# A change to a kernel

A Trainium2 kernel in raw Bass for eight cores. Each change is traced through the code before it is run; then its result is given, and at the end why.

## The inputs

From the reference program:

~~~python
D_MODEL = 1024
BATCH = 8
SEQ = 4096
DEPTH = 1
N_HEADS = 8
HEAD_DIM = 64
D_ATTN = N_HEADS * HEAD_DIM
BLOCK = 256
TOPK = 3
Q_CHUNK = 32
NUM_BUCKETS = 32
MAX_DISTANCE = 128
D_RNN = D_MODEL
RNN_BLOCKS = 16
RNN_BLOCK_DIM = D_RNN // RNN_BLOCKS
CONV_WIDTH = 4
LRU_C = 8.0
D_FF = 4 * D_MODEL
EPS = 1e-6
IN_SPLITS = (D_ATTN, D_ATTN, D_ATTN, D_RNN, D_RNN, D_MODEL, D_MODEL)
D_IN = sum(IN_SPLITS)
kernel_name = "hybrid_moba_rglru_gated_block"
def setup_inputs(seed: int = 0) -> dict:
    key = jax.random.key(seed)
    ks = jax.random.split(key, 20)
    L, D = DEPTH, D_MODEL
    nrm = lambda k, shape, s: jax.random.normal(k, shape, jnp.float32) * s
    u = jax.random.uniform(ks[13], (L, D_RNN), jnp.float32, minval=0.9, maxval=0.999)
    sa = u ** (1.0 / LRU_C)
    lam = jnp.log(sa) - jnp.log1p(-sa)
    return {
        "x": nrm(ks[0], (BATCH, SEQ, D), 1.0),
        "norm1_w": 1.0 + nrm(ks[1], (L, D), 0.02),
        "w_in": nrm(ks[2], (L, D, D_IN), D ** -0.5),
        "b_gate": nrm(ks[3], (L, 2, D), 0.1),
        "q_norm_w": 1.0 + nrm(ks[4], (L, HEAD_DIM), 0.02),
        "k_norm_w": 1.0 + nrm(ks[5], (L, HEAD_DIM), 0.02),
        "rel_bias": nrm(ks[6], (NUM_BUCKETS, N_HEADS), 0.2),
        "conv_w": nrm(ks[7], (L, CONV_WIDTH, D_RNN), CONV_WIDTH ** -0.5),
        "conv_b": nrm(ks[8], (L, D_RNN), 0.02),
        "w_rg_a": nrm(ks[9], (L, RNN_BLOCKS, RNN_BLOCK_DIM, RNN_BLOCK_DIM), RNN_BLOCK_DIM ** -0.5),
        "b_rg_a": nrm(ks[10], (L, D_RNN), 0.1),
        "w_rg_i": nrm(ks[11], (L, RNN_BLOCKS, RNN_BLOCK_DIM, RNN_BLOCK_DIM), RNN_BLOCK_DIM ** -0.5),
        "b_rg_i": nrm(ks[12], (L, D_RNN), 0.1),
        "lru_lambda": lam,
        "w_proj_attn": nrm(ks[14], (L, D_ATTN, D), D_ATTN ** -0.5),
        "w_proj_rnn": nrm(ks[15], (L, D_RNN, D), D_RNN ** -0.5),
        "w_out": nrm(ks[16], (L, D, D), D ** -0.5),
        "norm2_w": 1.0 + nrm(ks[17], (L, D), 0.02),
        "w_ff1": nrm(ks[18], (L, D, D_FF), D ** -0.5),
        "w_ff2": nrm(ks[19], (L, D_FF, D), D_FF ** -0.5),
    }
~~~

## The kernel

This version passes the check below. Parts that the changes do not touch are left out, as marked.

~~~python
import math
import heapq
import contextlib
import numpy as np
import ml_dtypes
import concourse.bass as bass
import concourse.mybir as mybir
from concourse.bass_utils import run_bass_kernel_spmd
F32 = mybir.dt.float32
BF16 = mybir.dt.bfloat16
AF = mybir.ActivationFunctionType
ALU = mybir.AluOpType
AX = mybir.AxisListType
S, D, NH, DH = 4096, 1024, 8, 64
DFF = 4096
NT, CH, NCH, TPC = 32, 512, 8, 4
NB = 16
EPS = 1e-6
NEG = -30000.0
NCORES = 8
class Op:
    __slots__ = ("eng", "fn", "reads", "writes", "dsem", "cost", "lat", "nbytes", "fam", "prio", "nowaw", "tag", "extra", "rate")
class Prog:
    ENGS = ("sync", "scalar", "vector", "gpsimd", "tensor")
    HOP = 120.0
    HOPT = 350.0
    CALM = (60000.0, 330000.0)
    SLACK = 6000.0
    SHARE = {"sync": 0.25, "gpsimd": 0.75}
    FAMS = {"exp": (0,), "tanh": (0, 1), "gelu": (1,), "sqrt": (2,), "ln": (3,), "expln": (3,)}
    def __init__(self):
        self.ops = []
        self.regions = {}
        self.serial = 0
        self.bias = 0.0
        self.latest = {}
    def region(self, name, lo, hi):
        self.serial += 1
        self.regions[name] = (lo, hi, self.serial)
    def add(self, eng, fn, reads=(), writes=(), dsem=None, cost=100.0, lat=0.0, nbytes=0, fam=None, nowaw=False, tag="", extra=(), rate=320.0):
        o = Op()
        o.rate = rate
        o.extra = extra
        o.eng, o.fn, o.reads, o.writes, o.dsem = eng, fn, tuple(reads), tuple(writes), dsem
        o.cost, o.lat, o.nbytes, o.fam, o.nowaw, o.tag = cost, lat, nbytes, fam, nowaw, tag
        o.prio = len(self.ops) + self.bias
        self.ops.append(o)
        for k in o.writes:
            self.latest[k] = len(self.ops) - 1
        return len(self.ops) - 1
    def after(self, *keys):
        return tuple(self.latest[k] for k in keys)
# ... lines 53 to 205 left out
    WGAP = 700.0
# ... lines 207 to 248 left out
    def emit(self, nc, final_keys, filler=None):
# ... lines 250 to 256 left out
        def skip(j, i):
            return ops[j].eng == "tensor" and ops[i].eng == "tensor"
# ... lines 259 to 313 left out
        sems = {s: stack.enter_context(nc.semaphore(s.replace(":", "_"))) for s in names}
# ... lines 315 to 318 left out
        def run(ename, h):
            for i in order[ename]:
                for s, v in waits[i]:
                    h.wait_ge(sems[s], v)
                ins = ops[i].fn(h)
                if sig[i] is not None:
                    ins.then_inc(sems[sig[i][0]], 16 if ops[i].dsem is not None else 1)
            if ename == "sync":
                for s, v in fw.items():
                    h.wait_ge(sems[s], v)
# ... lines 329 to 331 left out
                def _(e):
                    run("sync", e)
                @block.scalar
                def _(e):
                    run("scalar", e)
                @block.vector
                def _(e):
                    run("vector", e)
                @block.gpsimd
                def _(e):
                    run("gpsimd", e)
                @block.tensor
                def _(e):
                    run("tensor", e)
def _t5_bucket(n):
    n = np.maximum(n, 0)
    nf = np.maximum(n, 1).astype(np.float32)
    large = 16 + (np.log(nf / np.float32(16)) / np.float32(math.log(8.0)) * np.float32(16)).astype(np.int32)
    large = np.minimum(large, 31)
    return np.where(n < 16, n, large)
def _host_consts():
    c = {}
    c["c_identb"] = np.eye(128, dtype=np.float32).astype(ml_dtypes.bfloat16)
    G = np.zeros((33, 384), np.float32)
# ... lines 356 to 370 left out
def build_nc():
    nc = bass.Bass("TRN2", target_bir_lowering=False)
    def dt_in(name, shape, dt=F32):
        return nc.dram_tensor(name, list(shape), dt, kind="ExternalInput").ap()
    def scr(name, shape, dt):
        return nc.dram_tensor(name, list(shape), dt, kind="Internal").ap()
# ... lines 377 to 394 left out
    outT_d = nc.dram_tensor("outT", [D, S], F32, kind="ExternalOutput").ap()
    scr_w = scr("scr_w", [NH, 384], BF16)
    bt_s = scr("bt_s", [128, NH * 256], BF16)
    VW = 260
# ... lines 399 to 408 left out
    P = Prog()
    root = contextlib.ExitStack()
    st = [root]
    cur = [0]
    peak = [0]
    def fsize(ap):
        n_ = 1
        for d_ in ap.shape[1:]:
            n_ *= d_
        return n_
    def alloc(name, shape, dtype):
        h = st[-1].enter_context(nc.sbuf_tensor("s_" + name, [128] + list(shape), dtype, align_bytes=64))
        esz = 4 if dtype == F32 else 2
        n_ = esz
        for s_ in shape:
            n_ *= s_
        lo = (cur[0] + 63) // 64 * 64
        cur[0] = lo + n_
        peak[0] = max(peak[0], cur[0])
        P.region(name, lo, lo + n_)
        full = (slice(None),) * (len(shape) + 1)
        return h[full]
    with root:
        banks = [root.enter_context(nc.psum_tensor("bank%d" % i, [128, 512], F32)) for i in range(8)]
        bankf = [b[:, :] for b in banks]
        bankb = [b[:, :].bitcast(BF16) for b in banks]
        def op(eng, meth, reads, writes, tag="", cost=None, **kw):
            lat = 0.0
            fam = None
            if eng == "tensor":
                nmov = fsize(kw["rhs"]) if "rhs" in kw else 128
                c_ = max(nmov / 2.4 + 2.6, 28.0)
                if "rhs" in kw and kw["rhs"].dtype == F32:
                    c_ *= 4
                lat = 170.0
            else:
                ref = kw.get("out", kw.get("ap", kw.get("in_")))
                nel = fsize(ref)
                src = kw.get("in_", kw.get("in0", None))
                ps = any(r[0] == "B" and len(r) == 2 for r in reads)
                if eng == "scalar":
                    nel = max(nel, fsize(src))
                    c_ = (nel + (172 if ps else 224)) / 1.2 + 10.0
                    for p_ in ("scale", "bias"):
                        if p_ in kw and not isinstance(kw[p_], (int, float)):
                            c_ += 90.0
                    lat = 90.0
                elif eng == "vector":
                    if meth == "tensor_reduce":
                        nel = fsize(src)
                    r_ = 1.0
                    if meth in ("tensor_copy", "tensor_scalar", "memset"):
                        if src is not None and src.dtype == BF16 and ref.dtype == BF16:
                            r_ = 0.5
                        elif not ps:
                            r_ = 0.5
                    if meth == "tensor_tensor_scan":
                        r_ = 2.1
                    if meth == "reciprocal":
                        r_ = 6.0
                    c_ = nel * r_ / 0.96 + (150.0 if ps else 130.0)
                    if meth == "scalar_tensor_tensor":
                        c_ += 50.0
                else:
                    c_ = nel * (1.8 if meth == "tensor_tensor" else 1.4) + 150.0
                    if kw.get("op", None) == ALU.pow:
                        c_ = nel * 170.0 + 400.0
                if eng == "scalar" and "func" in kw:
                    fam = {AF.Exp: "exp", AF.Tanh: "tanh", AF.Ln: "ln", AF.Sqrt: "sqrt", AF.Gelu_apprx_tanh: "gelu"}.get(kw["func"])
                    fam = kw.pop("fam", fam)
            if cost is not None:
                c_ = cost
            return P.add(eng, lambda e, m=meth, kw=kw: getattr(e, m)(**kw), reads, writes, cost=c_, lat=lat, fam=fam, tag=tag or (writes[0] if writes else ""))
        def dma(q, out, in_, dsem, reads, writes, nowaw=False, extra=(), rate=320.0):
            esz = 4 if in_.dtype == F32 else 2
            nb = esz * in_.shape[0] * fsize(in_)
            return P.add(q, lambda e: e.dma_start(out=out, in_=in_), reads, writes, dsem=dsem,
                         cost=(1000.0 if q == "gpsimd" else 350.0), nbytes=nb, nowaw=nowaw, tag="dma:" + dsem, extra=extra, rate=(280.0 if q == "gpsimd" else rate))
        identb = alloc("identb", [128], BF16)
        pvec = alloc("pvec", [8, 11], F32)
        nwc = alloc("nwc", [8], F32)
# ... lines 490 to 496 left out
        onesf = alloc("onesf", [128], F32)
        BT = alloc("BT", [NH, 256], BF16)
# ... lines 499 to 501 left out
        st.pop().close()
        cur[0] = base2
        st.append(contextlib.ExitStack())
        wx = [alloc("wx%d" % p, [8, 256], BF16) for p in range(4)]
# ... lines 506 to 509 left out
        NR = 4
        xr = [alloc("xr%d" % i, [CH + 3], F32) for i in range(8)]
        endX = cur[0]
        st.append(contextlib.ExitStack())
        qc0 = alloc("qc0", [NH, CH], BF16)
        kc0 = alloc("kc0", [4, CH], BF16)
        vst2 = alloc("vst2", [NH, VW], BF16)
        vc0 = alloc("vc0", [NH, VW], BF16)
        NPA = 4
        PTa = [alloc("PTa%d" % i, [CH], BF16) for i in range(NPA)]
        otma = alloc("otma", [4, 512], BF16)
        oTa = alloc("oTa", [4, CH], BF16)
        rcpa = alloc("rcpa", [4], F32)
        tabx = alloc("tabx", [NH], F32)
        Gs = alloc("Gs", [384], F32)
        wrow = alloc("wrow", [384], BF16)
        Js = alloc("Js", [128], BF16)
        hk2 = alloc("hk2", [NH, 256], BF16)
        hTe = [alloc("hTe%d" % i, [8, 128], BF16) for i in range(2)]
        endA0 = cur[0]
        st.pop().close()
        cur[0] = endX
        RNAMES = (("cv", CH, F32), ("cvb", CH, BF16), ("rr", CH, F32), ("ii", CH, F32), ("aa", CH, F32), ("gq", CH, F32))
        cv, cvb, rr, ii, aa, gq = [[alloc("%s%d" % (nm, i), [n_], d_) for i in range(NR)] for nm, n_, d_ in RNAMES]
        endR = cur[0]
        assert endA0 <= endR
        NHB = 3
        hTb = [None] * 3
        for i in range(2):
            hTb[i] = alloc("hTb%d" % i, [TPC, 8, 128], BF16)
        NORN = 16
        baseB = baseO = cur[0]
        st.append(contextlib.ExitStack())
        wqkv = [alloc("wqkv%d" % j, [8, 512], BF16) for j in range(3)]
        NXS, NHT = 4, 6
        xs = [alloc("xs%d" % i, [D], F32) for i in range(NXS)]
        hb = [alloc("hb%d" % i, [D], BF16) for i in range(2)]
        junk = alloc("junk", [D], BF16)
        nw = alloc("nw", [D], F32)
        sq = [alloc("sq%d" % i, [512], F32) for i in range(2)]
# ... lines 550 to 552 left out
        kst = [alloc("kstr%d" % i, [4, 256], BF16) for i in range(2)]
        vst = alloc("vst", [NH, VW], BF16)
        stat = alloc("stat", [4], F32)
        mhalf = alloc("mhalf", [16], F32)
# ... lines 557 to 559 left out
        hT = [alloc("hT%d" % i, [8, 128], BF16) for i in range(NHT)]
        pA_peak = cur[0]
        orn, wga, wgr, wpr = [], [], [], []
        tok_tiles = x_d.rearrange("(n p) d -> n p d", p=128)
        def load_x(t, extra=()):
            dma("sync", xs[t % NXS], tok_tiles[t], "x%d" % (t % NXS), [], ["xs%d" % (t % NXS)], extra=extra)
        NE = 8
        kmeans = []
        def hslot(t):
            i = t if t < NE else (t - NE) % NHT
            return (hT[i], "hT%d" % i) if i < NHT else (hTe[i - NHT], "hTe%d" % (i - NHT))
# ... lines 571 to 574 left out
        WORD = (2, 0, 1)
        def load_w(j):
            for i in range(2):
                g = (2 * j + i) % 4
                dma("sync", stg[g], wqkv_d[WORD[j]].rearrange("p (a b) -> p a b", a=8)[:, 4 * i:4 * i + 4, :], "stg%d" % g, [], ["stg%d" % g])
        def cast_w(j):
            for i in range(2):
                g = (2 * j + i) % 4
                w_ = WORD[j]
                op(("gpsimd" if j else "vector", "scalar")[i], ("tensor_copy", "copy")[i], ["stg%d" % g], ["wqkv%d:%d" % (w_, i)], out=wqkv[w_][:, 4 * i:4 * i + 4, :], in_=stg[g])
# ... lines 585 to 599 left out
        def bias_table(late):
            op("vector", "memset", [], ["tabx"], ap=tabx[32:33, :], constant=NEG)
            dma("sync", tabx[0:32, :], relb_d, "c1a", [], ["tabx"], extra=late)
            dma("sync", Gs[0:33, :], cG_d, "c1b", [], ["Gs"], extra=late)
            dma("sync", Js, cJ_d, "c1c", [], ["Js"], extra=late)
        def bias_table1():
            b = tbank()
            op("tensor", "matmul", ["tabx", "Gs"], ["B%d" % b], out=bankf[b][0:8, 0:384], lhsT=tabx[0:33, :], rhs=Gs[0:33, :], start=True, stop=True)
            op("vector", "tensor_copy", ["B%d" % b], ["wrow"], out=wrow[0:8, :], in_=bankf[b][0:8, 0:384])
            dma("sync", scr_w, wrow[0:8, :], "c2", ["wrow"], ["scr_w"])
            dma("sync", hk2, bass.AP(scr_w.tensor, 0, [[1, 128], [384, NH], [1, 256]]), "c3", ["scr_w"], ["hk2"])
        def bias_table2(g):
            b = rbank()
            op("tensor", "matmul", ["hk2", "Js"], ["B%d" % b], out=bankf[b], lhsT=Js, rhs=hk2[:, 2 * g:2 * g + 2, :].rearrange("p a b -> p (a b)"), start=True, stop=True)
            op("vector", "tensor_copy", ["B%d" % b], ["BT"], out=BT[:, 2 * g:2 * g + 2, :], in_=bankf[b].rearrange("p (a b) -> p a b", a=2, b=256))
        def ring(banks_):
            box = [0]
            def take():
                b = banks_[box[0] % len(banks_)]
                box[0] += 1
                return b
            return take
# ... lines 622 to 652 left out
        def HST(t):
            h_, hk = hslot(t)
            dma("sync", h_s[t], h_, "st_" + hk, [hk], ["h_s%d" % t], extra=P.after("wqkv0:1") if t < NE else ())
        def FEmm(t, j):
            h_, hk = hslot(t)
            b = ebank() if t < NE else abank0()
            for dt_ in range(8):
                op("tensor", "matmul", [hk, "wqkv%d:%d" % (j, dt_ // 4)], ["B%d" % b], tag="qkv", out=bankf[b], lhsT=h_[:, dt_, :],
                   rhs=wqkv[j][:, dt_, :], start=(dt_ == 0), stop=(dt_ == 7))
            return b
        def FEv(t):
            c, tl = t // TPC, t % TPC
            v_, vk = (vc0, "vc0") if c == 0 else ((vst2, "vst2"), (vst, "vst"))[c % 2]
            b = FEmm(t, 2)
            op("scalar", "copy", ["B%d" % b], [vk], out=v_[:, :, 0:260].rearrange("p h (t e) -> p h t e", t=4)[:, :, tl, 0:64],
               in_=bankf[b].rearrange("p (a b) -> p a b", a=8, b=64))
            if tl == TPC - 1:
                dma("sync", v_s[:, :, c], v_, vk, [vk], ["v_s%d" % c], rate=200.0)
# ... lines 671 to 712 left out
                def kmean():
                    op("vector", "tensor_reduce", kks, ["kms"], out=kms, in_=k_, axis=AX.X, op=ALU.add)
                    for h2 in range(2):
                        op("vector", "tensor_scalar", ["kms"], ["kmBD:%d" % nb_], out=kmBD[h2 * 64:(h2 + 1) * 64, :, h2, nb_], in0=kms[h2 * 64:(h2 + 1) * 64, :],
                           scalar1=1.0 / 256, scalar2=None, op0=ALU.mult)
# ... lines 718 to 721 left out
        def attention0():
            units = []
            n = [0]
            def unit(h, kt):
                def f():
                    hp = h // 2
                    q0 = kt * 128
                    nq = CH - q0
                    nb_ = min(256, nq)
                    pi = n[0] % NPA
                    n[0] += 1
                    op("tensor", "matmul", ["kc0:%d" % kt] + ["qc0:%d" % i for i in range(kt, 4)], ["B6"], tag="S0", out=bankf[6][:, 0:nq],
                       lhsT=kc0[:, hp, q0:q0 + 128], rhs=qc0[:, h, q0:CH], start=True, stop=True)
                    op("vector", "tensor_tensor", ["B6", "BT"], ["B6"], tag="bias0", out=bankf[6][:, 0:nb_], in0=bankf[6][:, 0:nb_], in1=BT[:, h, 0:nb_], op=ALU.add)
                    op("scalar", "activation", ["B6"], ["PTa%d" % pi], out=PTa[pi][:, 0:nq], in_=bankf[6][:, 0:nq], func=AF.Exp, fam="expln")
                    for qt in range(kt, 4):
                        op("tensor", "matmul", ["PTa%d" % pi, "vc0"], ["B5"], tag="AV0", out=bankf[5][:, qt * 65:(qt + 1) * 65],
                           lhsT=PTa[pi][:, (qt - kt) * 128:(qt - kt + 1) * 128], rhs=vc0[:, h, kt * 65:(kt + 1) * 65], start=(kt == 0 and qt == 0),
                           stop=(kt == 3), skip_group_check=True)
                    if kt == 3:
                        o4 = bankf[5][:, 0:260].rearrange("p (a b) -> p a b", a=4, b=65)
                        op("vector", "reciprocal", ["B5"], ["rcpa"], out=rcpa, in_=o4[:, :, 64])
                        op("vector", "tensor_tensor", ["B5", "rcpa"], ["otma:%d" % h], out=otma[:, :, h * 64:(h + 1) * 64], in0=o4[:, :, 0:64],
                           in1=rcpa.unsqueeze(2).to_broadcast([128, 4, 64]), op=ALU.mult)
                return f
            def fin(qt):
                def f():
                    b = 5 + qt % 2
                    for g in range(4):
                        op("tensor", "transpose", ["otma:%d" % h for h in range(NH)] + ["identb"], ["B%d" % b], tag="oT0", out=bankb[b][:, g * 128:(g + 1) * 128],
                           in_=otma[:, qt, g * 128:(g + 1) * 128], identity=identb)
                    op("vector", "tensor_copy", ["B%d" % b], ["oTa:%d" % qt], out=oTa[:, :, qt * 128:(qt + 1) * 128],
                       in_=bankb[b][:, 0:512].rearrange("p (a b) -> p a b", a=4, b=128))
                    if qt == 3:
                        dma("sync", oT_s, oTa, "oTa", ["oTa:%d" % i for i in range(4)], ["oT_s"])
                return f
            return [unit(h, kt) for h in range(NH) for kt in range(4)] + [fin(qt) for qt in range(4)]
        wB = []
        for p in range(4):
# ... lines 761 to 765 left out
        def HLOAD(c):
            i = c % NHB
            dma("sync", hTb[i], h_s.rearrange("t p a b -> p t a b")[:, c * TPC:(c + 1) * TPC], "hTb%d" % i, ["h_s%d" % t for t in range(c * TPC, (c + 1) * TPC)], ["hTb%d" % i])
        def RNN(c, cts, bank):
            hk = ["hTb%d" % (c % NHB)]
            h_ = hTb[c % NHB]
            for ct in cts:
                r = ct % NR
                p = ct // 2
                o_ = (ct % 2) * 128
                bx, by = bank(), bank()
                for b, w_, wk in ((bx, wx[p], "wx%d" % p), (by, wy[p], "wy%d" % p)):
                    for dt_ in range(8):
                        op("tensor", "matmul", hk + [wk], ["B%d" % b], tag="xy", out=bankf[b], lhsT=w_[:, dt_, o_:o_ + 128], rhs=h_[:, :, dt_, :],
                           start=(dt_ == 0), stop=(dt_ == 7))
                if c == 0:
                    op("vector", "memset", [], ["xr%d:h" % ct], ap=xr[ct][:, 0:3], constant=0.0)
                else:
                    op("vector", "tensor_copy", ["xr%d:m" % ct], ["xr%d:h" % ct], out=xr[ct][:, 0:3], in_=xr[ct][:, CH:CH + 3])
                op("scalar", "copy", ["B%d" % bx], ["xr%d:m" % ct], out=xr[ct][:, 3:CH + 3], in_=bankf[bx])
                op("scalar", "activation", ["B%d" % bx, "pvec"], ["cv%d" % r], out=cv[r], in_=bankf[bx], func=AF.Identity, scale=pvec[:, ct, 3:4],
                   bias=pvec[:, ct, 4:5])
                op("scalar", "activation", ["B%d" % by], ["gq%d" % r], out=gq[r], in_=bankf[by], func=AF.Gelu_apprx_tanh)
                for j in range(3):
                    op("vector", "scalar_tensor_tensor", ["xr%d:m" % ct, "xr%d:h" % ct, "pvec", "cv%d" % r], ["cv%d" % r], out=cv[r], in0=xr[ct][:, j:j + CH],
                       scalar=pvec[:, ct, j:j + 1], in1=cv[r], op0=ALU.mult, op1=ALU.add)
                op("gpsimd", "tensor_copy", ["cv%d" % r], ["cvb%d" % r], out=cvb[r], in_=cv[r])
        def RNN2(c, g, bank):
            cts = range(NR * g, NR * g + NR)
            for ct in cts:
                r = ct % NR
                ba, bi = bank(), bank()
                op("tensor", "matmul", ["cvb%d" % r, "wbda"], ["B%d" % ba], tag="ai", out=bankf[ba], lhsT=wbda[:, ct, :], rhs=cvb[r], start=True, stop=True)
                op("tensor", "matmul", ["cvb%d" % r, "wbdi"], ["B%d" % bi], tag="ai", out=bankf[bi], lhsT=wbdi[:, ct, :], rhs=cvb[r], start=True, stop=True)
                op("scalar", "activation", ["B%d" % ba, "hbias"], ["rr%d" % r], out=rr[r], in_=bankf[ba], func=AF.Tanh, scale=0.5, bias=hbias[:, ct, 0:1])
                op("scalar", "activation", ["B%d" % bi, "hbias"], ["ii%d" % r], out=ii[r], in_=bankf[bi], func=AF.Tanh, scale=0.5, bias=hbias[:, ct, 1:2])
            for ct in cts:
                r = ct % NR
                op("scalar", "activation", ["rr%d" % r, "nsp"], ["aa%d" % r], out=aa[r], in_=rr[r], func=AF.Exp, scale=nsp[:, ct:ct + 1], bias=nsp[:, ct:ct + 1])
                op("vector", "tensor_scalar", ["aa%d" % r], ["aa%d" % r], out=aa[r], in0=aa[r], scalar1=1.0, scalar2=None, op0=ALU.min)
                op("gpsimd", "tensor_tensor", ["aa%d" % r], ["rr%d" % r], out=rr[r], in0=aa[r], in1=aa[r], op=ALU.mult)
            for ct in cts:
                r = ct % NR
                op("scalar", "activation", ["rr%d" % r], ["rr%d" % r], out=rr[r], in_=rr[r], func=AF.Sqrt, scale=-0.25, bias=0.25)
            for ct in cts:
                r = ct % NR
                op("vector", "scalar_tensor_tensor", ["ii%d" % r, "rr%d" % r], ["ii%d" % r], out=ii[r], in0=ii[r], scalar=1.0, in1=rr[r], op0=ALU.add, op1=ALU.mult)
                op("vector", "tensor_tensor", ["ii%d" % r, "cv%d" % r], ["cv%d" % r], out=cv[r], in0=ii[r], in1=cv[r], op=ALU.mult)
                op("vector", "tensor_tensor_scan", ["aa%d" % r, "cv%d" % r, "hstate", "hstate:%d" % ct], ["ii%d" % r], out=ii[r], data0=aa[r], data1=cv[r],
                   initial=hstate[:, ct:ct + 1], op0=ALU.mult, op1=ALU.add)
                op("vector", "tensor_copy", ["ii%d" % r], ["hstate:%d" % ct], out=hstate[:, ct:ct + 1], in_=ii[r][:, CH - 1:CH])
        def RNN3(c, g):
            for ct in range(NR * g, NR * g + NR):
                r = ct % NR
                so = (c * 8 + ct) % NORN
                op("gpsimd", "tensor_tensor", ["ii%d" % r, "gq%d" % r], ["orn%d" % so], out=orn[so], in0=ii[r], in1=gq[r], op=ALU.mult)
        for t in range(4):
            FEn(t)
# ... lines 824 to 887 left out
        cur[0] = baseB
        st.append(contextlib.ExitStack())
        orn += [alloc("orn%d" % i, [CH], BF16) for i in range(8)]
        baseC = cur[0]
# ... lines 892 to 894 left out
        def gatew(p):
            wgr[p] = alloc("wgr%d" % p, [8, 256], BF16)
            wpr[p] = alloc("wpr%d" % p, [8, 256], BF16)
# ... lines 898 to 906 left out
        cur[0] = baseD
# ... lines 908 to 919 left out
        dbank = ring([0, 1, 2, 3, 4, 5, 6, 7])
        def GA(c, m, bank):
            h_ = hTb[c % NHB]
            p, o_ = m // 2, (m % 2) * 128
# ... lines 924 to 936 left out
            dma("sync", t1_s[c, m], ta, tk, [tk], ["t1_s%d_%d" % (c, m)])
        def GR(c, m, bank):
            h_ = hTb[c % NHB]
            p, o_ = m // 2, (m % 2) * 128
            s = m % 2
            sos = [(c * 8 + i) % NORN for i in range(8)]
            b = bank()
            for dt_ in range(8):
                op("tensor", "matmul", ["hTb%d" % (c % NHB), "wgr%d" % p], ["B%d" % b], tag="gate", out=bankf[b], lhsT=wgr[p][:, dt_, o_:o_ + 128], rhs=h_[:, :, dt_, :],
                   start=(dt_ == 0), stop=(dt_ == 7))
            ta, tk = (t2[s], "t2_%d" % s) if c < NCH - 1 else t6[m % 6]
            op("scalar", "activation", ["B%d" % b, "hbias"], [tk], out=ta, in_=bankf[b], func=AF.Tanh, scale=0.5, bias=hbias[:, m, 3:4])
            b = bank()
            for kt in range(8):
                op("tensor", "matmul", ["orn%d" % sos[kt], "wpr%d" % p], ["B%d" % b], tag="pr", out=bankf[b], lhsT=wpr[p][:, kt, o_:o_ + 128],
                   rhs=orn[sos[kt]], start=(kt == 0), stop=(kt == 7))
            op("vector", "scalar_tensor_tensor", ["B%d" % b, tk], [tk], out=ta, in0=ta, scalar=1.0, in1=bankf[b], op0=ALU.add, op1=ALU.mult)
            if c == 0:
                dma("sync", t1x[s], t1_s[0, m], "t1x%d" % s, ["t1_s0_%d" % m], ["t1x%d" % s])
                op("gpsimd", "tensor_tensor", ["t2_%d" % s, "t1x%d" % s], ["mst%d" % s], out=mst[s], in0=t2[s], in1=t1x[s], op=ALU.add)
                dma("sync", mT_s[:, m, :], mst[s], "mst%d" % s, ["mst%d" % s], ["mT_s%d" % m])
                return
            dma("sync", rm_s[c, m], ta, tk, [tk], ["rm_s%d_%d" % (c, m)])
        wslab = [0]
        def WCAST(key):
            if wslab[0] < 16:
                i = wslab[0]
                dma("gpsimd", wff_s[i], wff_d[i], "wc%d" % (i % 4), [], ["wff_s%d" % i, "wcq%d" % (i % 4)], extra=P.after(key))
                wslab[0] += 1
        def WPS(p):
            dma("gpsimd", wps[p], wpa_d.rearrange("p (k n) -> p k n", k=4)[:, :, p * 256:(p + 1) * 256], "wps%d" % p, [], ["wps%d" % p])
        dma("sync", oTb, oT_s, "oTb", ["oT_s"], ["oTb"])
        for p in range(4):
            dma("gpsimd", wga[p], wr_d[2, p].rearrange("p (a b) -> p a b", a=8), "wga%d" % p, [], ["wga%d" % p])
            WPS(p)
        def WGR(p, key):
            dma("gpsimd", wgr[p], wr_d[3, p].rearrange("p (a b) -> p a b", a=8), "wgr%d" % p, [], ["wgr%d" % p], extra=P.after(key))
            dma("gpsimd", wpr[p], wpr_d[p].rearrange("p (a b) -> p a b", a=8), "wpr%d" % p, [], ["wpr%d" % p], extra=P.after(key))
        def stageB(s, g, between=None):
            if s + g > 0:
                RNN(s, range(NR * g, NR * g + NR), dbank)
            if g == 0 and 0 < s < NCH - 1:
                HLOAD(s + 1)
            for half in range(2):
                for m in range(4 * g + 2 * half, 4 * g + 2 * half + 2):
                    GA(s, m, dbank)
                    if s > 0:
                        GR(s - 1, m, dbank)
                if half == 0:
                    if between is not None:
                        between()
                    if s + g > 0:
                        RNN2(s, g, dbank)
                    RNN3(s, g)
            if s == 0:
                for p in (2 * g, 2 * g + 1):
                    WGR(p, "orn%d" % (4 * g + 3))
            if s == 1:
                if g == 0:
                    dma("gpsimd", wpo_s[:, 0:4 * D], wpa_d, "wc0", [], ["wpo_s0", "wcq0"], extra=P.after("orn8"))
                else:
                    dma("gpsimd", wpo_s[:, 4 * D:12 * D], wo_d, "wc1", [], ["wpo_s1", "wcq1"], extra=P.after("orn12"))
            elif s > 1:
                for _ in range(2):
                    WCAST("orn%d" % ((s * 8 + 4 * g) % NORN))
        for s in range(NCH):
            for g in range(2):
                if (s, g) != (NCH - 1, 1):
                    stageB(s, g)
        st.pop().close()
        st.pop().close()
        cur[0] = base2
        st.append(contextlib.ExitStack())
        wo = alloc("wo", [8, D], BF16)
        mT = alloc("mT", [8, CH], BF16)
        kTr = [alloc("kTr0", [S], BF16)]
        sqt = [alloc("sqt%d" % i, [CH], F32) for i in range(2)]
        alloc("gap", [16], F32)
        NX1 = 12
        x1T = [alloc("x1T%d" % i, [CH], F32) for i in range(8)]
        rcp = alloc("rcp", [4], F32)
        assert cur[0] <= endX, (cur[0], endX)
        qp = [alloc("qp%d" % i, [4, CH], BF16) for i in (1, 0)][::-1]
        kTr.append(alloc("kTr1", [S], BF16))
        Vr = [alloc("Vr%d" % i, [2 * NCH * VW], BF16) for i in range(2)]
        otm = alloc("otm", [4, 512], BF16)
        gm = alloc("gm", [NH, 16], F32)
        top8 = alloc("top8", [NH, 8], F32)
        sel = [alloc("sel%d" % i, [TPC, NH, 16], F32) for i in range(2)]
        accO = alloc("acc", [2, 4, 65], F32)
        tmpo = alloc("tmpo", [4, 65], F32)
        assert cur[0] <= endR, (cur[0], endR)
        NPT = 8
        PT = [alloc("PT%d" % i, [CH], BF16) for i in range(4)]
        ss = alloc("ss", [CH], F32)
        rs2 = alloc("rs2", [CH], F32)
        assert cur[0] <= endR + 8192, (cur[0], endR)
        wpa = alloc("wpa", [4, D], BF16)
        alloc("gap2", [(endR + 16384 - cur[0]) // 2], BF16)
        PT += [alloc("PT%d" % i, [CH], BF16) for i in (4, 5)]
        oT = [None, alloc("oT1", [4, CH], BF16)]
        NRL = 2
        rl = [alloc("rl0", [CH], F32)]
        assert cur[0] == baseC, (cur[0], baseC)
        h2T = alloc("h2T", [8, CH], BF16)
        NW = 4
        wsl2 = alloc("wsl2", [4096], BF16)
        wsl = [alloc("wsl%d" % i, [4096], BF16) for i in range(2)] + [wsl2]
        uT = alloc("uT", [16, CH], BF16)
        wsl.append(alloc("wsl3", [4096], BF16))
        x1T += [alloc("x1T%d" % i, [CH], F32) for i in range(8, NX1)]
        oT[0] = alloc("oT0", [4, CH], BF16)
        t1r = [alloc("t1r%d" % i, [CH], F32) for i in range(2)]
        rmr = [alloc("rmr%d" % i, [CH], F32) for i in range(2)]
        rl.append(alloc("rl1", [CH], F32))
        PT += [alloc("PT%d" % i, [CH], BF16) for i in (6, 7)]
        p2_peak = cur[0]
        SB = [0, 1, 2, 3]
        OB = 4
        DB = [5, 6, 7]
        gctr, pctr, hctr = [0], [0], [0]
        def gbank():
            b = DB[gctr[0] % 3]
            gctr[0] += 1
            return b
        def QLOAD(c):
            dma("sync", qp[c % 2], q_s[c], "qp%d" % (c % 2), ["q_s%d_0" % c, "q_s%d_1" % c], ["qp%d" % (c % 2)])
        def GM(c, tl):
            s = c % 2
            b = (c * TPC + tl) // 2
            bk = OB
            for hp in range(4):
                op("tensor", "matmul", ["qp%d" % s] + ["kmBD:%d" % i for i in range(b)] + ["kmBD"], ["B%d" % bk], tag="gm", out=bankf[bk][:, hp * 32:(hp + 1) * 32],
                   lhsT=qp[s][:, hp, tl * 128:(tl + 1) * 128], rhs=kmBD[:, hp, :, :].rearrange("p a b -> p (a b)"), start=True, stop=True)
            op("vector", "tensor_tensor", ["B%d" % bk, "mtab"], ["gm"], out=gm, in0=bankf[bk][:, 0:128].rearrange("p (a b) -> p a b", a=8, b=16),
               in1=mtab[:, b, :].unsqueeze(1).to_broadcast([128, 8, 16]), op=ALU.add)
            for h in range(NH):
                op("vector", "max", ["gm"], ["top8:%d" % h], cost=150.0, out=top8[:, h, :], in_=gm[:, h, :])
            op("vector", "tensor_tensor", ["gm"] + ["top8:%d" % h for h in range(NH)], ["sel%d:%d" % (s, tl)], out=sel[s][:, tl], in0=gm,
               in1=top8[:, :, 2:3].to_broadcast([128, 8, 16]), op=ALU.is_ge)
        kvuse = [[], []]
        def KVLOAD(c, p):
# ... lines 1079 to 1090 left out
        def PACK(c):
            return {1: 4, 2: 2, 3: 2}.get(c, 1)
        def attention(c):
# ... lines 1094 to 1100 left out
                def scores(ks, tiles):
                    def f(e):
                        for kt, j in tiles:
                            q0 = max(0, kt - 4 * c) * 128
                            for h2 in range(2):
                                ins = e.matmul(out=bankf[SB[2 * j + h2]][:, 0:CH - q0], lhsT=kTr[ks][h2 * 64:(h2 + 1) * 64, (pi_ * (4 * c + 4) + kt) * 128:(pi_ * (4 * c + 4) + kt + 1) * 128],
                                               rhs=qp[s][h2 * 64:(h2 + 1) * 64, p, q0:CH], start=True, stop=True)
                        return ins
                    return f
# ... lines 1110 to 1189 left out
            def fin(qt):
                def f():
                    bk = OB
                    for g in range(4):
                        op("tensor", "transpose", ["otm:%d" % h for h in range(NH)] + ["identb"], ["B%d" % bk], tag="oT", out=bankb[bk][:, g * 128:(g + 1) * 128],
                           in_=otm[:, qt, g * 128:(g + 1) * 128], identity=identb)
                    op("vector", "tensor_copy", ["B%d" % bk], ["oT%d:%d" % (s, qt)], out=oT[s][:, :, qt * 128:(qt + 1) * 128],
                       in_=bankb[bk][:, 0:512].rearrange("p (a b) -> p a b", a=4, b=128))
                return f
# ... lines 1199 to 1202 left out
        def WLOAD():
            i = wctr[0]
            if i >= NCH * 16:
                return
            wctr[0] += 1
            s = i % NW
            dma("sync", wsl[s], wff_s[i % 16], "wsl%d" % s, ["wff_s%d" % (i % 16)], ["wsl%d" % s])
        def gating(c):
            s = c % 2
            def unit(m):
                def f():
                    r = m % 2
                    ta, tk, ra, rk = t1r[r], "t1r%d" % r, rmr[r], "rmr%d" % r
                    dma("sync", ta, t1_s[c, m], tk, ["t1_s%d_%d" % (c, m)], [tk])
                    dma("sync", ra, rm_s[c, m], rk, ["rm_s%d_%d" % (c, m)], [rk])
                    b = gbank()
                    for kt in range(4):
                        op("tensor", "matmul", ["oT%d:%d" % (s, i) for i in range(4)] + ["wpa"], ["B%d" % b], tag="pa", out=bankf[b], lhsT=wpa[:, kt, m * 128:(m + 1) * 128],
                           rhs=oT[s][:, kt, :], start=(kt == 0), stop=(kt == 3))
                    op("vector", "scalar_tensor_tensor", ["B%d" % b, tk], [tk], out=ta, in0=ta, scalar=1.0, in1=bankf[b], op0=ALU.add, op1=ALU.mult)
                    op("gpsimd" if m % 2 == 0 else "vector", "tensor_tensor", [tk, rk], ["mT:%d" % m], out=mT[:, m, :], in0=ta, in1=ra, op=ALU.add)
                return f
            return [(870.0, unit(m)) for m in range(8)]
        def outproj(c):
            def unit(dt_):
                def f():
                    xi = (c * 8 + dt_) % NX1
                    xk = "x1T%d" % xi
                    dma("sync", x1T[xi], xT_d[dt_ * 128:(dt_ + 1) * 128, c * CH:(c + 1) * CH], "xl%d" % xi, [], [xk])
                    b = gbank()
                    for kt in range(8):
                        op("tensor", "matmul", ["mT:%d" % i for i in range(8)] + ["wo:0", "wo:1"], ["B%d" % b], tag="op", out=bankf[b], lhsT=wo[:, kt, dt_ * 128:(dt_ + 1) * 128],
                           rhs=mT[:, kt, :], start=(kt == 0), stop=(kt == 7))
                    op("vector", "scalar_tensor_tensor", ["B%d" % b, xk], [xk], out=x1T[xi], in0=bankf[b], scalar=0.5, in1=x1T[xi], op0=ALU.mult, op1=ALU.add)
                    if dt_ == 0:
                        op("scalar", "activation", [xk], ["ss"], out=ss, in_=x1T[xi], func=AF.Square, scale=D ** -0.5)
                    else:
                        q_ = dt_ % 2
                        op("scalar", "activation", [xk], ["sqt%d" % q_], out=sqt[q_], in_=x1T[xi], func=AF.Square, scale=D ** -0.5)
                        op("vector" if dt_ == 7 else "gpsimd", "tensor_tensor", ["sqt%d" % q_, "ss"], ["ss"], out=ss, in0=ss, in1=sqt[q_], op=ALU.add)
                    if dt_ == 7:
                        b2 = gbank()
                        op("tensor", "matmul", ["ss", "onesf"], ["B%d" % b2], tag="nrm", out=bankf[b2], lhsT=onesf, rhs=ss, start=True, stop=True)
                        op("scalar", "activation", ["B%d" % b2], ["rs2"], out=rs2, in_=bankf[b2], func=AF.Ln, bias=EPS)
                        op("scalar", "activation", ["rs2"], ["rs2"], out=rs2, in_=rs2, func=AF.Exp, scale=-0.5, fam="expln")
                        for d2 in range(8):
                            xj = (c * 8 + d2) % NX1
                            op("vector", "scalar_tensor_tensor", ["x1T%d" % xj, "rs2", "nwc"], ["h2T:%d" % d2], out=h2T[:, d2, :], in0=x1T[xj], scalar=nwc[:, d2:d2 + 1],
                               in1=rs2, op0=ALU.mult, op1=ALU.mult)
                return f
            return [(1750.0, unit(dt_)) for dt_ in range(8)]
        wuse = [0]
        rctr = [0]
        def W1(c, half):
            def unit(f_):
                def f():
                    if f_ % 4 == 0:
                        WLOAD()
                    s = wuse[0] % NW
                    if f_ % 4 == 3:
                        wuse[0] += 1
                    w_ = wsl[s].rearrange("p (a b) -> p a b", a=8)
                    b = gbank()
                    r = rctr[0] % NRL
                    rctr[0] += 1
                    for dt_ in range(8):
                        op("tensor", "matmul", ["h2T:%d" % dt_, "wsl%d" % s], ["B%d" % b], tag="W1", out=bankf[b], lhsT=w_[:, dt_, (f_ % 4) * 128:(f_ % 4 + 1) * 128],
                           rhs=h2T[:, dt_, :], start=(dt_ == 0), stop=(dt_ == 7))
                    op("scalar", "activation", ["B%d" % b], ["rl%d" % r], out=rl[r], in_=bankf[b], func=AF.Relu)
                    op("gpsimd" if f_ % 3 == 2 else "vector", "tensor_tensor", ["rl%d" % r], ["uT:%d" % f_], out=uT[:, f_, :], in0=rl[r], in1=rl[r], op=ALU.mult)
                return f
            return [(1730.0, unit(f_)) for f_ in range(16)]
        def W2(c, half):
            def unit(dt_):
                def f():
                    if dt_ % 2 == 0:
                        WLOAD()
                    s = wuse[0] % NW
                    if dt_ % 2 == 1:
                        wuse[0] += 1
                    w_ = wsl[s].rearrange("p (a b c) -> p a b c", a=2, b=16)
                    xi = (c * 8 + dt_) % NX1
                    xk = "x1T%d" % xi
                    b = gbank()
                    for f_ in range(16):
                        op("tensor", "matmul", ["uT:%d" % f_, "wsl%d" % s], ["B%d" % b], tag="W2", out=bankf[b], lhsT=w_[:, dt_ % 2, f_, :],
                           rhs=uT[:, f_, :], start=(f_ == 0), stop=(f_ == 15))
                    op("vector", "tensor_tensor", ["B%d" % b, xk], [xk], out=x1T[xi], in0=bankf[b], in1=x1T[xi], op=ALU.add)
                    if half == 1:
                        dma("sync", outT_d[dt_ * 128:(dt_ + 1) * 128, c * CH:(c + 1) * CH], x1T[xi], "xs%d" % xi, [xk], ["out%d_%d" % (c, dt_)])
                return f
            return [(3460.0, unit(dt_)) for dt_ in range(8)]
        gbank7 = ring([5, 6, 7])
        at1 = attention(1)
        kv1 = KVLOAD
        first = []
        def KVLOAD(c, h):
            return first.pop() if first else kv1(c, h)
        wpo = wpo_s.rearrange("p (a b) -> p a b", a=12)
        def early():
            for i in range(2):
                dma("sync", mT[:, 4 * i:4 * i + 4, :], mT_s[:, 4 * i:4 * i + 4, :], "mT%d" % i, ["mT_s%d" % m for m in range(4 * i, 4 * i + 4)], ["mT:%d" % m for m in range(4 * i, 4 * i + 4)])
                dma("sync", wo[:, 4 * i:4 * i + 4, :], wpo[:, 4 + 4 * i:8 + 4 * i, :], "wo", ["wpo_s1"], ["wo:%d" % i])
        stageB(NCH - 1, 1, early)
        for _, f in outproj(0):
            f()
        at1.pop(0)[1]()
        first.append(kv1(1, 0))
        def gate1u(m):
            def f():
                GR(NCH - 1, m, gbank7)
            return f
        dense = []
        marks = {}
        def extend(us):
            dense.extend(us)
        for m in range(8):
            extend([(3460.0, gate1u(m))])
            if m in (1, 3, 6):
                dense.append((0.0, WLOAD))
        dense.append((0.0, lambda: dma("sync", wpa, wpo[:, 0:4, :], "wpa", ["wpo_s0"], ["wpa"])))
        for c in range(NCH):
            nx = c + 1 < NCH
            extend(W1(c, 0))
            extend(W2(c, 0))
            w1 = W1(c, 1)
            w2 = W2(c, 1)
            if nx:
                ga = gating(c + 1)
                for i in range(16):
                    extend([w1[i]])
                    if i % 2 == 0:
                        if i == 0:
                            marks[c + 1] = len(dense)
                        extend([ga[i // 2]])
                o_ = outproj(c + 1)
                extend(o_[0:4])
                extend(w2[0:5])
                extend(o_[4:8])
                extend(w2[5:8])
            else:
                extend(w1)
                extend(w2)
        queue = [(u[0], u[1], 1) for u in at1]
        for c in range(2, NCH):
            for u in attention(c):
                queue.append((u[0], u[1], c))
        dcum = [0.0]
        for w, _ in dense:
# ... lines 1352 to 1365 left out
        def fill(e, b):
            return e.matmul(out=bankf[b], lhsT=ones, rhs=ones.unsqueeze(1).to_broadcast([128, 4, 128]), start=True, stop=True)
# ... lines 1368 to 1373 left out
    def f(a):
        return np.ascontiguousarray(np.asarray(a, dtype=np.float32))
    def ktile(w, cols):
        k, n = w.shape
        return np.ascontiguousarray(w.reshape(k // 128, 128, n // cols, cols).transpose(2, 1, 0, 3)).reshape(n // cols, 128, (k // 128) * cols)
# ... lines 1379 to 1413 left out
def kernel(**inputs):
    x = np.asarray(inputs["x"], dtype=np.float32)
    shared = _prep_inputs(inputs)
    nc = build_nc()
    in_maps = []
    for i in range(NCORES):
        m = dict(shared)
        m["x"] = np.ascontiguousarray(x[i])
        m["xT"] = np.ascontiguousarray(x[i].T)
        in_maps.append(m)
    res = run_bass_kernel_spmd(nc, in_maps, core_ids=list(range(NCORES)))
    return np.stack([np.ascontiguousarray(np.asarray(r["outT"], dtype=np.float32).T) for r in res.results], axis=0)
~~~

## The check

Each version is built for the chip and then run in the instruction-level simulator with its race detector on. The run must end, and the outputs must be finite and agree with the reference within bounds. A version can fail by a data race, a semaphore race, a deadlock, NaN or inf, wrong values, a read of memory that it has not written, or a refusal by the build. The simulator fills memory that was never written with NaN and refuses most reads of bytes that still belong to an earlier tile.

## Change 1, to the kernel above

~~~diff
--- before.py
+++ after.py
@@ -537,6 +537,8 @@
         hTb = [None] * 3
         for i in range(2):
             hTb[i] = alloc("hTb%d" % i, [TPC, 8, 128], BF16)
+            if i == 0:
+                alloc("gaph", [64], BF16)
         NORN = 16
         baseB = baseO = cur[0]
         st.append(contextlib.ExitStack())
@@ -790,7 +792,7 @@
                     op("vector", "scalar_tensor_tensor", ["xr%d:m" % ct, "xr%d:h" % ct, "pvec", "cv%d" % r], ["cv%d" % r], out=cv[r], in0=xr[ct][:, j:j + CH],
                        scalar=pvec[:, ct, j:j + 1], in1=cv[r], op0=ALU.mult, op1=ALU.add)
                 op("gpsimd", "tensor_copy", ["cv%d" % r], ["cvb%d" % r], out=cvb[r], in_=cv[r])
-        def RNN2(c, g, bank):
+        def RNN2(c, g, bank, between=None):
             cts = range(NR * g, NR * g + NR)
             for ct in cts:
                 r = ct % NR
@@ -799,6 +801,8 @@
                 op("tensor", "matmul", ["cvb%d" % r, "wbdi"], ["B%d" % bi], tag="ai", out=bankf[bi], lhsT=wbdi[:, ct, :], rhs=cvb[r], start=True, stop=True)
                 op("scalar", "activation", ["B%d" % ba, "hbias"], ["rr%d" % r], out=rr[r], in_=bankf[ba], func=AF.Tanh, scale=0.5, bias=hbias[:, ct, 0:1])
                 op("scalar", "activation", ["B%d" % bi, "hbias"], ["ii%d" % r], out=ii[r], in_=bankf[bi], func=AF.Tanh, scale=0.5, bias=hbias[:, ct, 1:2])
+            if between is not None:
+                between()
             for ct in cts:
                 r = ct % NR
                 op("scalar", "activation", ["rr%d" % r, "nsp"], ["aa%d" % r], out=aa[r], in_=rr[r], func=AF.Exp, scale=nsp[:, ct:ct + 1], bias=nsp[:, ct:ct + 1])
@@ -972,7 +976,7 @@
         def WGR(p, key):
             dma("gpsimd", wgr[p], wr_d[3, p].rearrange("p (a b) -> p a b", a=8), "wgr%d" % p, [], ["wgr%d" % p], extra=P.after(key))
             dma("gpsimd", wpr[p], wpr_d[p].rearrange("p (a b) -> p a b", a=8), "wpr%d" % p, [], ["wpr%d" % p], extra=P.after(key))
-        def stageB(s, g, between=None):
+        def stageB(s, g, between=None, between2=None):
             if s + g > 0:
                 RNN(s, range(NR * g, NR * g + NR), dbank)
             if g == 0 and 0 < s < NCH - 1:
@@ -986,7 +990,7 @@
                     if between is not None:
                         between()
                     if s + g > 0:
-                        RNN2(s, g, dbank)
+                        RNN2(s, g, dbank, between2)
                     RNN3(s, g)
             if s == 0:
                 for p in (2 * g, 2 * g + 1):
@@ -1016,29 +1020,30 @@
         x1T = [alloc("x1T%d" % i, [CH], F32) for i in range(8)]
         rcp = alloc("rcp", [4], F32)
         assert cur[0] <= endX, (cur[0], endX)
-        qp = [alloc("qp%d" % i, [4, CH], BF16) for i in (1, 0)][::-1]
+        h2T = alloc("h2T", [8, CH], BF16)
         kTr.append(alloc("kTr1", [S], BF16))
-        Vr = [alloc("Vr%d" % i, [2 * NCH * VW], BF16) for i in range(2)]
+        oT = [None, alloc("oT1", [4, CH], BF16)]
+        PT = [alloc("PT5", [CH], BF16)]
+        qp = [alloc("qp0", [4, CH], BF16)]
+        Vr = [None, alloc("Vr1", [2 * NCH * VW], BF16)]
         otm = alloc("otm", [4, 512], BF16)
-        gm = alloc("gm", [NH, 16], F32)
-        top8 = alloc("top8", [NH, 8], F32)
         sel = [alloc("sel%d" % i, [TPC, NH, 16], F32) for i in range(2)]
         accO = alloc("acc", [2, 4, 65], F32)
         tmpo = alloc("tmpo", [4, 65], F32)
-        assert cur[0] <= endR, (cur[0], endR)
         NPT = 8
-        PT = [alloc("PT%d" % i, [CH], BF16) for i in range(4)]
+        cur[0] = max(cur[0], endR)
+        Vr[0] = alloc("Vr0", [2 * NCH * VW], BF16)
+        wpa = alloc("wpa", [4, D], BF16)
+        PT = [alloc("PT%d" % i, [CH], BF16) for i in range(5)] + PT
+        NRL = 2
+        rl = [alloc("rl0", [CH], F32)]
+        gm = alloc("gm", [NH, 16], F32)
+        top8 = alloc("top8", [NH, 8], F32)
+        assert cur[0] <= baseC, (cur[0], baseC)
+        cur[0] = baseC
+        qp.append(alloc("qp1", [4, CH], BF16))
         ss = alloc("ss", [CH], F32)
         rs2 = alloc("rs2", [CH], F32)
-        assert cur[0] <= endR + 8192, (cur[0], endR)
-        wpa = alloc("wpa", [4, D], BF16)
-        alloc("gap2", [(endR + 16384 - cur[0]) // 2], BF16)
-        PT += [alloc("PT%d" % i, [CH], BF16) for i in (4, 5)]
-        oT = [None, alloc("oT1", [4, CH], BF16)]
-        NRL = 2
-        rl = [alloc("rl0", [CH], F32)]
-        assert cur[0] == baseC, (cur[0], baseC)
-        h2T = alloc("h2T", [8, CH], BF16)
         NW = 4
         wsl2 = alloc("wsl2", [4096], BF16)
         wsl = [alloc("wsl%d" % i, [4096], BF16) for i in range(2)] + [wsl2]
@@ -1223,7 +1228,16 @@
                     op("gpsimd" if m % 2 == 0 else "vector", "tensor_tensor", [tk, rk], ["mT:%d" % m], out=mT[:, m, :], in0=ta, in1=ra, op=ALU.add)
                 return f
             return [(870.0, unit(m)) for m in range(8)]
-        def outproj(c):
+        def outproj(c, later=None):
+            def norm():
+                b2 = gbank()
+                op("tensor", "matmul", ["ss", "onesf"], ["B%d" % b2], tag="nrm", out=bankf[b2], lhsT=onesf, rhs=ss, start=True, stop=True)
+                op("scalar", "activation", ["B%d" % b2], ["rs2"], out=rs2, in_=bankf[b2], func=AF.Ln, bias=EPS)
+                op("scalar", "activation", ["rs2"], ["rs2"], out=rs2, in_=rs2, func=AF.Exp, scale=-0.5, fam="expln")
+                for d2 in range(8):
+                    xj = (c * 8 + d2) % NX1
+                    op("vector", "scalar_tensor_tensor", ["x1T%d" % xj, "rs2", "nwc"], ["h2T:%d" % d2], out=h2T[:, d2, :], in0=x1T[xj], scalar=nwc[:, d2:d2 + 1],
+                       in1=rs2, op0=ALU.mult, op1=ALU.mult)
             def unit(dt_):
                 def f():
                     xi = (c * 8 + dt_) % NX1
@@ -1241,14 +1255,10 @@
                         op("scalar", "activation", [xk], ["sqt%d" % q_], out=sqt[q_], in_=x1T[xi], func=AF.Square, scale=D ** -0.5)
                         op("vector" if dt_ == 7 else "gpsimd", "tensor_tensor", ["sqt%d" % q_, "ss"], ["ss"], out=ss, in0=ss, in1=sqt[q_], op=ALU.add)
                     if dt_ == 7:
-                        b2 = gbank()
-                        op("tensor", "matmul", ["ss", "onesf"], ["B%d" % b2], tag="nrm", out=bankf[b2], lhsT=onesf, rhs=ss, start=True, stop=True)
-                        op("scalar", "activation", ["B%d" % b2], ["rs2"], out=rs2, in_=bankf[b2], func=AF.Ln, bias=EPS)
-                        op("scalar", "activation", ["rs2"], ["rs2"], out=rs2, in_=rs2, func=AF.Exp, scale=-0.5, fam="expln")
-                        for d2 in range(8):
-                            xj = (c * 8 + d2) % NX1
-                            op("vector", "scalar_tensor_tensor", ["x1T%d" % xj, "rs2", "nwc"], ["h2T:%d" % d2], out=h2T[:, d2, :], in0=x1T[xj], scalar=nwc[:, d2:d2 + 1],
-                               in1=rs2, op0=ALU.mult, op1=ALU.mult)
+                        if later is None:
+                            norm()
+                        else:
+                            later.append(norm)
                 return f
             return [(1750.0, unit(dt_)) for dt_ in range(8)]
         wuse = [0]
@@ -1303,11 +1313,14 @@
             for i in range(2):
                 dma("sync", mT[:, 4 * i:4 * i + 4, :], mT_s[:, 4 * i:4 * i + 4, :], "mT%d" % i, ["mT_s%d" % m for m in range(4 * i, 4 * i + 4)], ["mT:%d" % m for m in range(4 * i, 4 * i + 4)])
                 dma("sync", wo[:, 4 * i:4 * i + 4, :], wpo[:, 4 + 4 * i:8 + 4 * i, :], "wo", ["wpo_s1"], ["wo:%d" % i])
-        stageB(NCH - 1, 1, early)
-        for _, f in outproj(0):
-            f()
-        at1.pop(0)[1]()
+            at1.pop(0)[1]()
+        norm0 = []
+        def early2():
+            for _, f in outproj(0, norm0):
+                f()
+        stageB(NCH - 1, 1, early, early2)
         first.append(kv1(1, 0))
+        norm0.pop()()
         def gate1u(m):
             def f():
                 GR(NCH - 1, m, gbank7)
~~~

### Trace

1. The hunks in order.
 - `gaph`: 128 bytes between `hTb0` and `hTb1`.
 - `RNN2`: a `between` hook after its matmul/Tanh loop.
 - `stageB`: passes `between2` to it.
 - Phase-2 layout: `h2T`, `oT1`, `PT5`, `qp0`, `Vr0/1`, `wpa`, `PT0..4`, `rl0`, `gm`, `top8`, `qp1`, `ss`, `rs2` all move.
 - `outproj`: the norm tail becomes `norm()`, called at once or appended to `later`.
 - Driver: the first unit of `at1` moves into `early`. `outproj(0)` moves into `early2`. `kv1(1, 0)` and the norm follow `stageB(7,1)`.

2. Sizes in bytes per partition, with a = `endX` rounded up to 64. Phase 1: cv 0..8192, cvb ..12288, rr ..20480, ii ..28672, aa ..36864, gq ..45056 = `endR`. hTb0 is endR..+8192, gaph ..+8320, hTb1 ..+16512 = `baseB`. `orn0..7` run from +16512 to +24704 = `baseC`.

3. Does the new block fit below `endR`? The start after `rcp` is asserted to be at most `endX`, so h2T starts at a or lower. From a as the worst start: h2T 8192, kTr1 16384, oT1 20480, PT5 21504, qp0 25600, Vr1 (2*8*260*2 = 8320) 33920, otm 38016, sel0 40064, sel1 42112, acc (2080) 44192. tmpo then starts at 44224 and ends at 45264. That worst start would pass endR by 208 bytes and push Vr0 from 45056 to 45312, and `max` would allow it. The printed part of phase 2 from base2 is 16384+8192+8192+4096+64+16384+16 = 53328. Phase 1 has wx 16384, some unprinted allocations, and xr 8*2112-52 = 16844. If the unprinted ones are wy 16384 and two 2048-byte gate weights, endX is 53708 and a is 53760. Then h2T starts at 53376, which is a-384, tmpo ends at 44880, and Vr0 sits at endR..+8320. In the worst case Vr0 reaches into hTb1, which step 7 tests.

4. The rest above endR. With Vr0 at endR: wpa +8320..+16512, exactly hTb1. PT0..4 ..+21632, rl0 ..+23680, gm ..+24192, top8 ..+24448. The assert `cur[0] <= baseC` (24704) holds, and it leaves exactly 256 spare, so even the worst shift of 256 passes. From baseC: qp1 4096 + ss 2048 + rs2 2048 = 8192, the size h2T had there. Everything later shifts only by the 128 bytes of gaph. The total cannot be formed from the printed lines; growth is 128.

5. Names. `PT` becomes PT0..4, PT5, then 6 and 7: eight entries in order. `qp` = [qp0, qp1]. `Vr[0]` is filled. `oT[0]` is filled later by the unchanged line. One `h2T` allocation remains. No operand changes dtype or memory.

6. Does `early2` destroy live phase-1 data? It is called after all RNN2 matmuls of ct 4..7 have been added and before Exp.
 - mT and wo loads in `early` were already there, after RNN's `wx`/`wy` matmuls.
 - `sqt` at base2+32768..36864 falls on what is probably `wbda`/`wbdi`. Their last readers are the loop just finished, which is why the hook sits there.
 - `x1T0..7` end below endX and fall on `xr`, whose last readers are the convolutions in RNN(7, 4..7), already added.
 - cv, ii, rr, aa and gq lie above a, and none of wo, mT, sqt, x1T or rcp reaches them.

 The remaining writes of `outproj(0, norm0)` are ss and PSUM.

7. ss is at baseC+4096, and half 1 of stageB(7,1) still runs GA(7,6), GR(6,6), GA(7,7), GR(6,7). What lived there? `HLOAD` uses slot c%3: chunk 7 is slot 1, chunk 6 slot 0, chunk 5 slot 2. Slots 0 and 1 are below baseB and still live; slot 2 had its last reader in GR(5,7) of stage 6. hTb2's allocation is in the left-out lines after baseC; a size of 8192 right at baseC matches qp1+ss+rs2 exactly. That is probable, not shown. Vr0 is written by `kv1(1, 0)` only after stageB, when hTb0 (GR(6)) is finished. hTb1 is still read by the eight `GR(7, m)` units. wpa is loaded after them. Vr0 stays out of hTb1 if tmpo ends by endR, which the gaph size is evidently cut for: 8192+128 = 8320.

8. Is h2T safe at its new place over xr7, cv? It is written only by `norm0.pop()()`, after stageB(7,1), so the scan and RNN3 precede it in program order. norm for chunk 0 reads x1T0..7 and ss. Half 1 of stageB uses neither name, so ss survives. `gbank` advances 8 times in early2, then once in norm. Keys B5..B7 are shared with dbank, and tensor/engine dependencies go by key.

9. Does the first unit of attention(1), now in `early`, write something live? Its body is left out. If it only runs `QLOAD(1)`, it writes qp1 at baseC, in the dead slot of step 7. Previously qp1 lay over the start of cv, live at this point, so the move fits that reading. If it also ran `GM(1, tl)`, gm/top8 would land on orn7 (+23680..), which GR(6,6) and GR(6,7) still read. sel1 (39680..41728) would land on gq1/gq2, which RNN3(7,1) reads later. That would spoil live data. The printed lines do not say whether chunk 1 needs GM in that unit, so no fault can be charged from them.

10. Engine neighbours. Square in early2 sits between Tanh and Exp on ScalarE. The Trainium skill says cheap functions appear in every table set as filler, and Square keeps `fam` None. The gpsimd adds read SBUF only. `kv1(1, 0)` before norm is a set of loads into kTr/Vr, which norm does not touch. All new dependencies point backwards in program order, so no cycle follows from them.

11. Later chunks. `outproj(c+1)` has `later=None`, so norm runs in unit 7 as before. In chunk 1 W1(0) reads h2T before outproj(1) rewrites it. PT0..4 and rl0 over orn0..6 are used once orn0..7 are finished, since GR(7) reads orn8..15.

12. Weighing. Layout, hook position and deferred norm agree with the lifetimes that can be read. The riskiest new access is the early first attention unit; `qp.append(alloc("qp1", ...))` at baseC covers its query load, while gating in that unit would spoil orn7 and gq. Printed lines show no fault, so the forecast is a pass with that reservation.

Verdict before the run: it passes the check (chance of passing: 74 in 100).

### Result

The version failed with a data race.

~~~text
RaceCondition: Single-core race (core 0)
WRITE(s_orn7) without proper synchronization with prior op WRITE(s_qp1) that updates d_qp1 to 16, but this WRITE only waited on d_qp1 >= 0. The prior op is SDMA packets on HWDGE queue of SP (qSPDynamicHW) engines 0,1,2,3,4,5,6,7,8,9,10,11,12,13,14,15 (#238 on engine 0).
Prior Instruction I-504 :  SP DMACopy out=[dt.bfloat16@s_qp1_set:[[2048, 128], [1, 2048]]] in=[dt.bfloat16@q_s_set+262144:[[2048, 128], [1, 2048]]] queue=qSPDynamicHW mode=Copy oob_is_err=True cce_op=AluOpType.bypass single_packet=False ant_dge_precooked=True  update:S[d_qp1]+=16
Current Instruction I-12930 :  PL TensorTensor out=[dt.bfloat16@s_orn7_set:[[512, 128], [1, 512]]] in=[dt.float32@s_ii3_set:[[512, 128], [1, 512]], dt.float32@s_gq3_set:[[512, 128], [1, 512]]] op=AluOpType.mult  update:S[e_gpsimd]++1
~~~

## Trying a fix

The Pool write of `orn7` (I-12930) waits for no count of `d_qp1`, although the SP load of `qp1` (I-504, chunk 1) wrote shared bytes. By `P.region` they are disjoint: `orn7` ends at `baseC`, where `qp1` starts. But `cur[0] = baseC` moves only the bookkeeping; `nc.sbuf_tensor` places `qp1` right behind `top8`. The tracked `top8` ends at endR+24448, `baseC` is endR+24704: `qp1` starts at least 256 bytes inside `orn7`, and no dependency is derived. `cur[0] = max(cur[0], endR)` likewise leaves `Vr0` and its followers lower than tracked. The old layout reserved such space with `alloc("gap2", ...)`. Both jumps need real padding, computed from the 64-byte-rounded end. Moving `qp1` alone would leave the later addresses false.

~~~diff
--- before.py
+++ after.py
@@ -1032,5 +1032,9 @@
         tmpo = alloc("tmpo", [4, 65], F32)
         NPT = 8
-        cur[0] = max(cur[0], endR)
+        def padto(name, end):
+            n_ = end - (cur[0] + 63) // 64 * 64
+            if n_ > 0:
+                alloc(name, [n_ // 2], BF16)
+        padto("gapv", endR)
         Vr[0] = alloc("Vr0", [2 * NCH * VW], BF16)
         wpa = alloc("wpa", [4, D], BF16)
@@ -1041,5 +1045,5 @@
         top8 = alloc("top8", [NH, 8], F32)
         assert cur[0] <= baseC, (cur[0], baseC)
-        cur[0] = baseC
+        padto("gapq", baseC)
         qp.append(alloc("qp1", [4, CH], BF16))
         ss = alloc("ss", [CH], F32)
~~~

The allocator and the tracked regions now advance together, so `qp1` starts at `baseC`, clear of `orn7`, and every later overlap gets its dependency. The intended layout is kept and no tracked address changes. Real space rises by the padding, to likely 128 bytes above the original; a full partition would refuse it. The hidden risks are the left-out first unit of `attention(1)`, if it also gates, and the unprinted place of `hTb2`. Both look unlikely, so a pass is favoured. Chance of passing: 85 in 100.

The patched version passed the check.

The run confirms the cure: with both gaps allocated, the map and the tensors agree, though nothing was run on a chip. Neither `padto` call was tested alone, and the need for the first rests on a guess at left-out lines. No overlap and no part of the change is given up, only some padding. The figures endR+24448 and "at least 256 bytes" hold if `tmpo` ends by endR, as step 3 reads the left-out lines; the printed lines alone, with the removed assert, bound the gap before `qp1` only to at least 128 bytes. Neither feared hidden fault showed. No other place to mend shows in the printed lines.

## Why change 1 failed

The rule comes from the code: `alloc` gets its real address from `nc.sbuf_tensor(...)`, entered on the stack, and `cur[0]` feeds the map from which the waits are derived. In the first kernel the allocated `gap2` and `assert cur[0] == baseC` kept the two equal. A chip would be harmed: the bytes are shared, and the Trainium skill's architecture overview calls unsynchronised access to the same memory a real hazard.

The trace in hindsight. Steps 3 and 4 went wrong. Step 3 says that "Vr0 sits at endR..+8320", and step 4 says that the assert "leaves exactly 256 spare" and "From baseC: qp1". Both take `cur[0]` for the allocator.

`h = st[-1].enter_context(nc.sbuf_tensor(...))` never receives `lo`. Elsewhere, where the lines beside an assignment that resets `cur[0]` are printed, it goes with a stack change, and the removed lines padded with a real tensor.

Step 4's "Everything later shifts only by the 128 bytes of gaph" is also false: in the failing version real tensors after `top8` lie below the map, by at least 256 bytes if `tmpo` ends by endR. Step 7's "ss is at baseC+4096" and its match of `qp1`+`ss`+`rs2` with a slot at `baseC` hold only in the map, and step 12's agreement of the layout falls with it. So does step 9's statement that the query load "writes qp1 at baseC, in the dead slot of step 7".

Step 3's worst start could have been ruled out. The old layout's `tmpo` would then have ended at 45136, beyond 45056, against the removed `assert cur[0] <= endR`, which the first kernel passed.

Step 9's conditional gating fault would be in the patched version too, which keeps the same call in `early`. It passed, so no run shows that fault.

To carry over. Where a kernel records addresses in its own cursor beside a stack allocator, check that each assignment to the cursor goes with a real allocation or stack change. Otherwise dependencies are computed for bytes that the tensors do not occupy.
